# A change to a kernel

A Trainium2 kernel in raw Bass. Each change is traced through the code before it is run; then its result is given, and at the end why.

## The inputs

From the reference program:

~~~python
D_MODEL = 1024
BATCH = 1
SEQ = 2048
DEPTH = 1
CHUNK = 64
Q_BLOCK = 128
MIX_WIDTH = D_MODEL
DIFF_WIDTH = MIX_WIDTH // 2
HGRN_WIDTH = MIX_WIDTH - DIFF_WIDTH
DIFF_HEAD_DIM = 64
DIFF_HEADS = DIFF_WIDTH // (2 * DIFF_HEAD_DIM)
HGRN_EXPAND = 128
HGRN_HEADS = HGRN_WIDTH // HGRN_EXPAND
HGRN_DK = HGRN_EXPAND
HGRN_DV = HGRN_WIDTH // HGRN_HEADS
D_FF = ((8 * D_MODEL + 3 * 256 - 1) // (3 * 256)) * 256
NORM_EPS = 1e-6
IN_WIDTHS = (
    2 * DIFF_HEADS * DIFF_HEAD_DIM,
    2 * DIFF_HEADS * DIFF_HEAD_DIM,
    DIFF_HEADS * 2 * DIFF_HEAD_DIM,
    HGRN_HEADS * HGRN_DK,
    HGRN_HEADS * HGRN_DK,
    HGRN_HEADS * HGRN_DV,
    HGRN_HEADS * HGRN_DV,
)
D_IN = sum(IN_WIDTHS)
SPLIT_POINTS = tuple(int(v) for v in np.cumsum(IN_WIDTHS)[:-1])
kernel_name = "hymba_diffattn_hgrn2_trunk"
_drawn_inputs = setup_inputs
def setup_inputs(seed: int = 0) -> dict:
    key = jax.random.key(seed)
    ks = jax.random.split(key, 17)
    def normal(k, shape, scale):
        return jax.random.normal(k, shape, jnp.float32) * scale
    return {
        "x": normal(ks[0], (BATCH, SEQ, D_MODEL), 1.0),
        "attn_norm_g": 1.0 + normal(ks[1], (DEPTH, D_MODEL), 0.02),
        "w_in": normal(ks[2], (DEPTH, D_MODEL, D_IN), D_MODEL ** -0.5),
        "q_norm_g": 1.0 + normal(ks[3], (DEPTH, DIFF_HEAD_DIM), 0.02),
        "k_norm_g": 1.0 + normal(ks[4], (DEPTH, DIFF_HEAD_DIM), 0.02),
        "lambda_q1": normal(ks[5], (DEPTH, DIFF_HEAD_DIM), 0.1),
        "lambda_k1": normal(ks[6], (DEPTH, DIFF_HEAD_DIM), 0.1),
        "lambda_q2": normal(ks[7], (DEPTH, DIFF_HEAD_DIM), 0.1),
        "lambda_k2": normal(ks[8], (DEPTH, DIFF_HEAD_DIM), 0.1),
        "subln_g": 1.0 + normal(ks[9], (DEPTH, 2 * DIFF_HEAD_DIM), 0.02),
        "lower_bounds": normal(ks[10], (DEPTH, HGRN_HEADS * HGRN_DK), 0.1),
        "hgrn_norm_g": 1.0 + normal(ks[11], (DEPTH, HGRN_DV), 0.02),
        "w_out": normal(ks[12], (DEPTH, MIX_WIDTH, D_MODEL), MIX_WIDTH ** -0.5),
        "ffn_norm_g": 1.0 + normal(ks[13], (DEPTH, D_MODEL), 0.02),
        "w_gate": normal(ks[14], (DEPTH, D_MODEL, D_FF), D_MODEL ** -0.5),
        "w_up": normal(ks[15], (DEPTH, D_MODEL, D_FF), D_MODEL ** -0.5),
        "w_down": normal(ks[16], (DEPTH, D_FF, D_MODEL), D_FF ** -0.5),
    }
def setup_inputs(seed=0):
    import zlib
    import numpy as np
    out = dict(_drawn_inputs(seed))
    spreads = {}
    factors = {'q_norm_g': 4.432,
     'k_norm_g': 5.52,
     'lambda_q1': 8.0,
     'lambda_k2': 2.952,
     'subln_g': 4.934,
     'hgrn_norm_g': 6.869,
     'ffn_norm_g': 4.325}
    for name, (base, spread) in spreads.items():
        noise = np.random.default_rng([zlib.crc32(name.encode()), seed]).standard_normal(out[name].shape)
        drawn = base * np.exp(spread * noise) if base else spread * noise
        out[name] = __import__('jax').numpy.asarray(drawn.astype(out[name].dtype))
    for name, factor in factors.items():
        out[name] = (out[name] * factor).astype(out[name].dtype)
    return out
~~~

## The kernel

This version passes the check below. Parts that the changes do not touch are left out, as marked.

~~~python
import math
from contextlib import ExitStack
import concourse.bass as bass
from concourse import mybir
P = 128
D = 1024
SEQ = 2048
DH = 64
HEADS = 4
W = 512
D_FF = 2816
EPS = 1e-6
LINE = 512
LAM_INIT = 0.8 - 0.6
TB = 512
BLOCKS = SEQ // TB
SUB = TB // P
HGRN_LEVELS = P.bit_length() - 1
KS = D // P
UC = 256
UT = UC // P
HALF_SLABS = KS // 2
FS = D_FF // P
OPERANDS = 7
AT_B11, AT_T2, AT_T4, AT_T3, AT_T1, AT_B21, AT_B22 = range(OPERANDS)
AT_A11, AT_S2, AT_A22, AT_S3, AT_S1, AT_A12, AT_S4, AT_A21 = range(OPERANDS + 1)
# ... lines 27 to 33 left out
    def __init__(self, sem, credit=0):
        self.sem, self.credit = sem, credit
# ... lines 36 to 49 left out
    def sb(self, name, shape, dt=F32):
        gap = -Alloc.used % LINE
        if gap and math.prod(shape[1:]) * 4 >= LINE:
            self.place(f"{name}_gap", [P, gap // 4], F32)
        return self.place(name, shape, dt)
    def bank(self, name):
        return self.ctx.enter_context(self.nc.psum_tensor(f"{self.prefix}_{name}", [P, 512], F32))
    def sem(self, name):
        return self.ctx.enter_context(self.nc.semaphore(f"{self.prefix}_{name}"))
# ... lines 59 to 102 left out
def sum_quadrants(nc, pool, f, made, done):
    nc.gpsimd.tensor_tensor(f[:, AT_S1], f[:, AT_A21], f[:, AT_A22], ALU.add).then_inc(made, 1)
    nc.gpsimd.tensor_tensor(f[:, AT_S3], f[:, AT_A11], f[:, AT_A21], ALU.subtract).then_inc(made, 1)
    pool.wait_ge(made, done + 1)
    nc.gpsimd.tensor_tensor(f[:, AT_S2], f[:, AT_S1], f[:, AT_A11], ALU.subtract).then_inc(made, 1)
    pool.wait_ge(made, done + 3)
    nc.gpsimd.tensor_tensor(f[:, AT_S4], f[:, AT_A12], f[:, AT_S2], ALU.subtract).then_inc(made, 1)
# ... lines 110 to 123 left out
def load_operand(sp, source, dst, sem):
    sp.dma_start(dst[:].bitcast(F32), source).then_inc(sem, 16)
# ... lines 126 to 128 left out
        self.shared, self.lent = shared, lent
# ... lines 130 to 144 left out
        self.full = a.sb("full", [P, OPERANDS + 1, HALF_SLABS, P])
# ... lines 146 to 175 left out
def project(nc, x, attn_g, w_in, q_g, k_g, ident, pair_sel, eps, out, masks, early, lambdas, subln_g, hgrn_g, w_out,
# ... lines 177 to 180 left out
    UNITS = 2 * len(ORDER)
    TOTAL = BLOCKS * UNITS
# ... lines 183 to 191 left out
    with ExitStack() as ctx:
# ... lines 193 to 238 left out
        first_hi_made = a.sem("first_hi_made")
# ... lines 240 to 274 left out
        def _(sp):
# ... lines 276 to 300 left out
            def load_early():
# ... lines 302 to 311 left out
                sp.dma_start(early.g_col[:], subln_g.rearrange("(p o) -> p o", o=1)).then_inc(early.small_in, 16)
                sp.dma_start(early.rg_col[:], hgrn_g.rearrange("(p o) -> p o", o=1)).then_inc(early.small_in, 16)
# ... lines 314 to 360 left out
        def _(pool):
            make_level_masks(nc, pool, masks, mask_work, mask_step)
            pool.wait_ge(mask_step, 4 * masks.shape[1])
            for i in range(HALF_SLABS):
                pool.wait_ge(piece_in, 16 * (i + 1))
                nc.gpsimd.tensor_tensor(mask_work[:], b22, b12, ALU.subtract).then_inc(piece_made, 1)
                pool.wait_ge(piece_made, 4 * i + 1)
                nc.gpsimd.tensor_tensor(b12, b12, b11, ALU.subtract).then_inc(piece_made, 1)
                pool.wait_ge(piece_made, 4 * i + 2)
                nc.gpsimd.tensor_tensor(b22, b22, b12, ALU.subtract).then_inc(piece_made, 1)
                pool.wait_ge(piece_made, 4 * i + 3)
                nc.gpsimd.tensor_tensor(b21, b22, b21, ALU.subtract).then_inc(piece_made, 1)
        @block.scalar
        def _(act):
            def split_w(n):
# ... lines 376 to 380 left out
                nc.scalar.activation(w_hi[n % 2][:], w_raw[n % 2][:], ACT.Copy).then_inc(w_hi_made, 1)
# ... lines 382 to 388 left out
            def root_x(nb, tiles):
                act.wait_ge(squares_made, nb * SUB + tiles.stop)
                nc.scalar.activation(x_rms[:, tiles], x_sumsq[:, tiles], ACT.Sqrt, bias=eps[:], scale=1.0 / D).then_inc(x_rms_made, 1)
            def first_h_high(half, s):
                act.wait_ge(first_turned, half * KS + s // 2 * 2 + 2)
                src = first_banks[half][s // 2][:, s % 2 * 2 * P:(s % 2 + 1) * 2 * P]
                nc.scalar.activation(h_hi[0][:, s, half * 2 * P:(half + 1) * 2 * P], src, ACT.Copy,
                                     scale=g_col[:, s:s + 1]).then_inc(first_hi_made, 1)
            def h_high(nb, s):
                act.wait_ge(slab_turned, (nb - 1) * KS + s + 1)
                nc.scalar.activation(h_hi[nb % 2][:, s, :], turned[s % 2][:], ACT.Copy, scale=g_col[:, s:s + 1]).then_inc(h_hi_made, 1)
# ... lines 400 to 410 left out
            def finish(gi):
                first, second = stage[gi % 2]
                if kind(gi) in (Q, K):
                    T = QK_GROUPS.index(gi) * SUB
                    for t in range(SUB):
# ... lines 416 to 420 left out
                        nc.scalar.activation(qk_rms[:, t, :], qk_sumsq[:, t, :], ACT.Sqrt, bias=eps[:], scale=1.0 / DH).then_inc(rms_made, 1)
# ... lines 422 to 424 left out
                for t in range(SUB):
# ... lines 426 to 431 left out
                    else:
                        nc.scalar.activation(first[:, t, :], prod[t][:], ACT.Copy).then_inc(tile_read, 1)
# ... lines 434 to 466 left out
        def _(dve):
            def split_w(n):
                dve.wait_ge(w_hi_made, n + 1)
                nc.vector.tensor_tensor(w_lo[n % 2][:], w_raw[n % 2][:], w_hi[n % 2][:].bitcast(F32), ALU.subtract).then_inc(w_lo_made, 1)
# ... lines 471 to 476 left out
            def first_h_low(half, s):
                dve.wait_ge(first_hi_made, half * KS + s // 2 * 2 + 2)
                src = first_banks[half][s // 2][:, s % 2 * 2 * P:(s % 2 + 1) * 2 * P]
                tok = slice(half * 2 * P, (half + 1) * 2 * P)
                nc.vector.scalar_tensor_tensor(out=h_lo[0][:, s, tok], in0=src, scalar=g_col[:, s:s + 1],
                                               in1=h_hi[0][:, s, tok].bitcast(F32), op0=ALU.mult,
                                               op1=ALU.subtract).then_inc(first_lo_made, 1)
            def h_low(nb, s):
                dve.wait_ge(h_hi_made, (nb - 1) * KS + s + 1)
                nc.vector.scalar_tensor_tensor(out=h_lo[nb % 2][:, s, :], in0=turned[s % 2][:], scalar=g_col[:, s:s + 1],
                                               in1=h_hi[nb % 2][:, s, :].bitcast(F32), op0=ALU.mult,
                                               op1=ALU.subtract).then_inc(h_lo_made, 1)
# ... lines 489 to 500 left out
            def finish(gi):
                first, second = stage[gi % 2]
                if kind(gi) in (Q, K):
                    T = QK_GROUPS.index(gi) * SUB
                    for t in range(SUB):
                        dve.wait_ge(sq_made, T + t + 1)
                        nc.vector.tensor_reduce(qk_sumsq[:, t, :], qk_sq[t % 2][:].rearrange("p (h n) -> p h n", n=DH), AX.X,
                                                ALU.add).then_inc(sums_made, 1)
# ... lines 509 to 552 left out
        def _(pe):
# ... lines 554 to 578 left out
            for n in range(TOTAL):
                b, u = divmod(n, UNITS)
                gi, half = n // 2, n % 2
                hi, lo, wh, wl = h_hi[b % 2], h_lo[b % 2], w_hi[half], w_lo[half]
# ... lines 583 to 585 left out
                for t in range(SUB):
# ... lines 587 to 594 left out
                    for k in range(KH):
                        s = half * KH + k
                        start, stop = s == 0, s == KS - 1
                        if kind(gi) in (HQ, HF):
                            pe.matmul(prod[t][:], wh[:, k, tile], hi[:, s, :], start=start, stop=False)
                            pe.matmul(prod[t][:], wh[:, k, tile], lo[:, s, :], start=False, stop=False)
                            last = pe.matmul(prod[t][:], wl[:, k, tile], hi[:, s, :], start=False, stop=stop)
                        else:
                            pe.matmul(prod[t][:], hi[:, s, tile], wh[:, k, :], start=start, stop=False)
                            pe.matmul(prod[t][:], hi[:, s, tile], wl[:, k, :], start=False, stop=False)
                            last = pe.matmul(prod[t][:], lo[:, s, tile], wh[:, k, :], start=False, stop=stop)
                    if half:
                        last.then_inc(tile_done, 1)
                    elif t == SUB - 1:
# ... lines 609 to 612 left out
                        turn_norm(gi - 1, t - 1)
                        turn_norm(gi - 1, t)
# ... lines 615 to 621 stand in the diff
    HALF = HEADS // 2
    HC = HALF * CH
# ... lines 624 to 630 left out
    STEPS = SEQ // P
    TOTAL = HEADS * STEPS
# ... lines 633 to 640 left out
    CHUNKS = SEQ // 512 + HEADS
# ... lines 642 to 680 left out
    assert all(len(runs[s, 0]) == len(runs[s, 1]) for s in range(TOTAL))
# ... lines 682 to 685 left out
    LAST_CHUNKS = (0, *range(TURNS, CHUNKS), *range(1, TURNS))
    LATE_CHUNKS = LAST_CHUNKS[2:]
# ... lines 688 to 693 stand in the diff
        return h * CHUNKS + order_of(h).index(c)
    def chunks_at(s):
# ... lines 696 to 699 left out
        if 0 < h < HEADS and 0 <= first < CHUNKS:
# ... lines 701 to 704 left out
    for s in range(TOTAL + 2):
        if 1 <= s <= TOTAL:
# ... lines 707 to 711 left out
    with ExitStack() as ctx:
# ... lines 713 to 760 left out
        q_in = [early.q_in, a.sem("q_in1")]
        k_first_in = [early.k_in, a.sem("k_first_in1")]
# ... lines 763 to 783 left out
        rf_in, rqk_in = early.rf_in, early.rqk_in
# ... lines 785 to 793 left out
        r_gated = r.sem("gated")
        r_rms_made = r.sem("rms_made")
# ... lines 796 to 803 stand in the diff
            if h < HEADS - 1:
                return stage[n % STAGES][:]
            m, at = divmod(n - h * CHUNKS, TURNS)
            return expo[TOTAL % 2][:, m, at * 512:(at + 1) * 512]
# ... lines 808 to 815 left out
        def runs_of(t, side, m, right):
            return half(t, side).rearrange("p (n s j) -> p n s j", s=2, j=1 << m)[:, :, right, :]
        def factor(side, m, right):
# ... lines 819 to 822 left out
        def _(sp):
# ... lines 824 to 833 left out
            def load_tokens(tile, name, b, sem):
                sp.dma_start(tile[:], mid[name][b * TB:(b + 1) * TB, :].rearrange("(c p) n -> p c n", p=P)).then_inc(sem, 16)
            def store(h, c):
# ... lines 837 to 842 left out
                sp.dma_start(dst, staged_at(h, c)).then_inc(last_stored[c > 0] if h == HEADS - 1 else stored[n % STAGES], 16)
# ... lines 844 to 850 left out
            for h in range(HEADS):
                last = h == HEADS - 1
                if not last:
# ... lines 854 to 860 left out
                    load_features(sp, mid["hf"], h + 1, rf[:], rf_in)
                step_scored(h, GROUP - 1)
                load_q(h, 2)
                if h:
                    for c in range(CHUNKS):
# ... lines 866 to 868 left out
                step_scored(h, 2 * GROUP - 1)
                load_q(h, 3)
# ... lines 871 to 877 stand in the diff
                    sp.wait_ge(fill_done, filled(h, fill_at("k", 1, CH - 1)))
                    load_features(sp, mid["hk"], h + 1, rk[:], rqk_in)
# ... lines 880 to 882 left out
                    load_features(sp, mid["hq"], h + 1, rq[:], rqk_in)
# ... lines 884 to 887 left out
            for c in LAST_CHUNKS:
                store(HEADS - 1, c)
                if c == 0:
                    sp.wait_ge(fill_done, filled(HEADS - 1, len(FILLS) - 1))
                    for b in range(STAGES):
# ... lines 893 to 899 stand in the diff
                src = whole[m][:] if m else rf[:].rearrange("p h n -> p (h n)")
                src = src.rearrange("p (n s) -> p n s", s=2)
# ... lines 902 to 914 left out
            for h in range(HEADS):
# ... lines 916 to 932 left out
                if h + 1 < HEADS:
# ... lines 934 to 937 left out
                        product(h + 1, m)
# ... lines 939 to 946 stand in the diff
                b = s % 2
# ... lines 948 to 951 left out
            def take_group(s, g):
# ... lines 953 to 957 left out
                nc.scalar.activation(wt[k % WT][:, 0:n], turned[slot % 2][:, 0:n], ACT.Copy).then_inc(slot_taken, 1)
            def take_chunk(h, c):
                slot, n = SLOT["f", h, c], chunk_number(h, c)
                act.wait_ge(slot_turned, slot + 1)
                if h == HEADS - 1:
                    act.wait_ge(slot_turned, SLOT["w", TOTAL - 2, groups_of(TOTAL - 2) - 1] + 1)
# ... lines 964 to 966 left out
                nc.scalar.activation(staged_at(h, c), turned[slot % 2][:], ACT.Copy, scale=col[:]).then_inc(slot_taken, 1)
                act.wait_ge(slot_taken, slot + 1)
                act.sem_inc(staged, 1)
            def read_output(s):
                h, j = divmod(s, STEPS)
                act.wait_ge(group_used, WEIGH[s, groups_of(s) - 1] + 1)
                nc.scalar.activation(o_all[h % 2][:, j, :], out_bank[:, 0:P], ACT.Copy, scale=inv[:, s % 2, 0:1]).then_inc(o_read, 1)
# ... lines 974 to 977 left out
            def read_fill(h, n):
# ... lines 979 to 982 left out
                if kind == "k":
                    nc.scalar.activation(k_tok[:, c].rearrange("p h n -> p (h n)"), fill_bank[:], ACT.Copy).then_inc(fill_read, 1)
# ... lines 985 to 989 left out
                nc.scalar.activation(ro[:, c], fill_bank[:], ACT.Copy).then_inc(fill_read, 1)
            def take_row_roots(h, first, end):
                act.wait_ge(o_squared, h * STEPS + end)
                nc.scalar.activation(o_rms[:, first:end], o_sumsq[:, first:end], ACT.Sqrt, bias=eps[:], scale=1.0 / P).then_inc(o_rms_made, 1)
            def take_roots(h, rows):
                act.wait_ge(r_summed, (h + 1) * CH)
                nc.scalar.activation(ro_rms[:], ro_sumsq[:].rearrange("p c h -> p (c h)"), ACT.Sqrt, bias=eps[:], scale=1.0 / C).then_inc(r_rms_made, 1)
                take_row_roots(h, 0, rows)
            def normalise(h, c):
                if c < TURNS:
                    act.wait_ge(o_rrms_made, h + 1)
                    for t in range(c * GROUP, (c + 1) * GROUP):
                        nc.scalar.activation(o_all[h % 2][:, t, :], o_all[h % 2][:, t, :], ACT.Copy, scale=o_rrms[:, t:t + 1]).then_inc(o_normed, 1)
                else:
# ... lines 1004 to 1006 left out
                    for t in range(CH):
                        part = ro[:, t, head * C:(head + 1) * C]
                        at = t * HEADS + head
                        nc.scalar.activation(part, part, ACT.Copy, scale=ro_rrms[:, at:at + 1]).then_inc(r_scaled, 1)
            act.wait_ge(chain, 2)
            nc.scalar.activation(lam_exps[:], lam_dots[:], ACT.Exp).then_inc(lam_exp_made, 1)
            for s in range(TOTAL + 2):
# ... lines 1014 to 1031 left out
                        read_fill(h, 2 * j + 1)
                for g in groups[2:]:
# ... lines 1034 to 1039 stand in the diff
                    take_chunk(head, c)
                for head, c in chunks_at(s + 1) if s < TOTAL else ():
                    normalise(head, c)
        @block.vector
        def _(dve):
# ... lines 1045 to 1057 left out
            def combine(s):
                b, n_runs = s % 2, len(runs[s, 0])
                dve.wait_ge(exp_made, runs_through(s, 1))
                nc.vector.tensor_reduce(total[:, b, :], row_sum[:, b, :, 0:n_runs], AX.X, ALU.add).then_inc(total_made, 1)
# ... lines 1062 to 1068 left out
                nc.vector.scalar_tensor_tensor(out=expo[b][:, 0, 0:n], in0=expo[b][:, 1, 0:n], scalar=ratio[:, b:b + 1],
                                               in1=expo[b][:, 0, 0:n], op0=ALU.mult, op1=ALU.add).then_inc(combined, 1)
            def read_fill(h, n):
# ... lines 1072 to 1076 left out
                if kind == "diagonal":
                    nc.vector.tensor_tensor(rscore[:, side * HALF + at], src.rearrange("p (c t) -> p c t", t=C),
                                            ident[:].unsqueeze(1).to_broadcast([P, CH, C]), ALU.mult).then_inc(fill_read, 1)
# ... lines 1080 to 1087 left out
                else:
# ... lines 1089 to 1097 left out
                    nc.vector.tensor_reduce(ro_sumsq[:, at], ro_sq[:].rearrange("p (h n) -> p h n", n=C), AX.X, ALU.add).then_inc(r_summed, 1)
# ... lines 1099 to 1129 left out
            for n in range(2):
                nc.vector.tensor_tensor_reduce(out=lams[:, 2 * n, :], in0=lams[:, 2 * n, :], in1=lams[:, 2 * n + 1, :], scale=1.0,
                                               scalar=0.0, op0=ALU.mult, op1=ALU.add, accum_out=lam_dots[:, n:n + 1]).then_inc(chain, 1)
            nc.vector.tensor_scalar(g_col[:], g_col[:], 1.0 - LAM_INIT, None, ALU.mult).then_inc(chain, 1)
            dve.wait_ge(lam_exp_made, 1)
            nc.vector.tensor_tensor(neg_lam[:], lam_exps[:, 1:2], lam_exps[:, 0:1], ALU.subtract).then_inc(chain, 1)
            dve.wait_ge(chain, 4)
            nc.vector.tensor_scalar(neg_lam[:], neg_lam[:], -LAM_INIT, None, ALU.add).then_inc(chain, 1)
            dve.wait_ge(chain, 5)
            for s in range(TOTAL + 2):
                h, j = divmod(s, STEPS)
                live = s < TOTAL
# ... lines 1142 to 1144 left out
                if 1 <= s <= TOTAL:
# ... lines 1146 to 1154 left out
                if s == LAST_ROOTS:
                    invert_roots(HEADS - 1, EARLY_ROWS)
# ... lines 1157 to 1165 stand in the diff
                j = s % STEPS
                q, b = slice(j % GROUP * P, (j % GROUP + 1) * P), s // GROUP % 2
                for n, (bank, key, width) in enumerate(runs[s, m]):
# ... lines 1169 to 1172 left out
                    for k in range(key, key + width, 512):
# ... lines 1174 to 1176 left out
                        keys = k_rest[:, m, k - TB:k - TB + wide] if k >= TB else k_first[s // STEPS % 2][:, m, 0:wide]
# ... lines 1178 to 1265 left out
            for s in range(TOTAL + 2):
# ... lines 1267 to 1296 left out
                    if g + 2 in groups:
                        turn(s - 1, g + 2)
# ... lines 1299 to 1305 stand in the diff
    GROUPS = OUT_GROUPS + 2 * PER_HALF
    STARTS = (0, OUT_GROUPS, OUT_GROUPS + PER_HALF)
# ... lines 1308 to 1313 left out
    with ExitStack() as ctx:
        a = Alloc(nc, ctx, "feed")
# ... lines 1316 to 1322 stand in the diff
        ff_sum = ahead.ff_sum
        t3 = a.sb("t3", [P, HALF_SLABS * P])
# ... lines 1325 to 1334 left out
        full_in = [first_full_in, a.sem("full_in")]
        b_in = [*first_b_in, *(a.sem(f"b_in{i}") for i in range(len(first_b), OPERANDS))]
# ... lines 1337 to 1342 stand in the diff
        b_lo_made = a.sem("b_lo_made")
        prod_done = a.sem("prod_done")
# ... lines 1345 to 1359 left out
        t_made = a.sem("t_made")
        quads_stored = a.sem("quads_stored")
# ... lines 1362 to 1367 stand in the diff
            return g in STARTS
        def closes_set(g):
# ... lines 1370 to 1395 left out
        def _(sp):
# ... lines 1397 to 1403 left out
            def load_b(n, i):
                if n:
                    sp.wait_ge(prod_done, OPERANDS * (STARTS[n] - 1) + i + 1)
# ... lines 1407 to 1425 left out
            def store_quads(p):
                sp.wait_ge(slab_read, 2 * HALF_SLABS * (p + 1))
# ... lines 1428 to 1442 left out
            def store_sums(g):
                sp.wait_ge(ff_summed, 4 * (ups_before(g) + 1))
# ... lines 1445 to 1450 stand in the diff
            for g in range(GROUPS):
                p = turns(g)
                for pos in range(OPERANDS):
                    if closes_set(g) and pos:
                        load_b(set_of(g) + 1, pos)
# ... lines 1456 to 1475 left out
                    if g == GROUPS - 1 and pos == 2:
                        sp.wait_ge(a_lo_made, 3 * (GROUPS - 1))
                        ahead.load_pieces(sp, w_down, (0, 1))
                        sp.wait_ge(prod_done, OPERANDS * g + 1)
# ... lines 1480 to 1492 left out
        def _(pool):
# ... lines 1494 to 1496 left out
            def differences(p):
                b11, b12, b21, b22 = (results[1][:, n, :] for n in range(4))
                pool.wait_ge(slab_read, 2 * HALF_SLABS * (p + 1))
                if p:
                    pool.wait_ge(t_stored, 16 * 4 * p)
                nc.gpsimd.tensor_tensor(t3[:], b22, b12, ALU.subtract).then_inc(t_made, 1)
                pool.wait_ge(t_made, 4 * p + 1)
                nc.gpsimd.tensor_tensor(b12, b12, b11, ALU.subtract).then_inc(t_made, 1)
                pool.wait_ge(t_made, 4 * p + 2)
                pool.wait_ge(quads_stored, 16 * 3 * (p + 1))
                nc.gpsimd.tensor_tensor(b22, b22, b12, ALU.subtract).then_inc(t_made, 1)
                pool.wait_ge(t_made, 4 * p + 3)
                nc.gpsimd.tensor_tensor(b21, b22, b21, ALU.subtract).then_inc(t_made, 1)
            def ff_sums(g):
                done = 4 * ups_before(g)
                pool.wait_ge(used, 4 * (g + 1))
# ... lines 1513 to 1521 stand in the diff
                    differences(turns(g))
# ... lines 1523 to 1525 left out
        def _(act):
            def high(g, batch):
                first, end, sums, after = ((0, 2, 3, 2), (2, 4, 3, 4), (4, 7, 4, 7))[batch]
# ... lines 1529 to 1538 stand in the diff
                else:
                    act.wait_ge({TILE12: c12_made, TILE21: c21_made, TILE22: c22_made}[tile], g + 1)
# ... lines 1541 to 1547 left out
            def copy_first(g):
                act.wait_ge(prod_done, OPERANDS * g + 1)
# ... lines 1550 to 1552 left out
                elif is_up(g):
# ... lines 1554 to 1557 left out
                nc.scalar.activation(c21(g), x_bank[g % 2][:], ACT.Copy).then_inc(s1_made, 1)
            def root(p, f, tile):
                n = 2 * p + f
                act.wait_ge(used, 4 * p + tile + 1)
                if p:
                    act.wait_ge(slab_turned, HALF_SLABS * p)
                nc.scalar.activation(h_tok[:, f, :], x_tok[:, f, :], ACT.Square, accum_out=sumsq[:, n:n + 1]).then_inc(squared, 1)
                act.wait_ge(squared, 2 * p + 2 - f)
                nc.scalar.activation(rms[:, n:n + 1], sumsq[:, n:n + 1], ACT.Sqrt, bias=eps[:], scale=1.0 / D).then_inc(rms_made, 1)
            def scale(p, f):
                n = 2 * p + f
                act.wait_ge(rrms_made, 2 * p + 2 - f)
                nc.scalar.activation(h_tok[:, f, :], x_tok[:, f, :], ACT.Copy, scale=rrms[:, n:n + 1]).then_inc(h_scaled, 1)
            def read_slab(p, s):
                act.wait_ge(slab_turned, HALF_SLABS * p + s + 1)
# ... lines 1573 to 1575 left out
                src = turned[s % 2][:].rearrange("p (k f n) -> p k f n", k=2, n=P)
                for k in range(2):
# ... lines 1578 to 1584 stand in the diff
            for g in range(GROUPS):
                p = turns(g)
                for pos in range(OPERANDS):
                    if pos == 0:
# ... lines 1589 to 1594 left out
                        if not opens_set(g):
# ... lines 1596 to 1625 left out
                    if closes_set(g) and pos in EARLY:
                        high_b(set_of(g) + 1, EARLY[pos])
                if opens_set(g):
                    high(g + 1, 1)
            act.wait_ge(prod_done, OPERANDS * (GROUPS - 1) + 2)
            for c, part in enumerate(ahead.parts):
                act.wait_ge(ahead.f_in[c], 16)
                nc.scalar.activation(ahead.f_hi[:, part, :], ahead.f_raw[:, part, :], ACT.Copy).then_inc(ahead.f_hi_made, 1)
            act.wait_ge(ahead.w_in[0], 16)
            nc.scalar.activation(ahead.w_hi, ahead.w_raw[0][:, 0, 0:512], ACT.Copy).then_inc(ahead.w_hi_made, 1)
        @block.vector
        def _(dve):
            def low(g, batch):
                first, end = ((0, 2), (2, 4), (4, 7))[batch]
                dve.wait_ge(a_hi_made, 3 * g + batch + 1)
# ... lines 1641 to 1648 stand in the diff
                else:
                    dve.wait_ge({TILE12: c12_made, TILE21: c21_made, TILE22: c22_made}[tile], g + 1)
                if g < OUT_GROUPS:
                    f, t = PLACE[tile]
                    dst = x_tok[:, f, t * TB:(t + 1) * TB]
                    dve.wait_ge(x_in[f], 16 * (g + 1))
                    nc.vector.tensor_tensor(dst, result(g, tile), dst, ALU.add).then_inc(used, 1)
                elif not is_up(g):
# ... lines 1657 to 1665 left out
            def make_u2(g):
                dve.wait_ge(prod_done, OPERANDS * g + 2)
# ... lines 1668 to 1672 left out
                nc.vector.tensor_tensor(c12(g), y_bank[:], c21(g), ALU.add).then_inc(u2_made, 1)
            def make_v2(g):
                dve.wait_ge(prod_done, OPERANDS * g + 4)
# ... lines 1676 to 1680 left out
                nc.vector.tensor_tensor(c22(g), y_bank[:], c21(g), ALU.add).then_inc(v2_made, 1)
            def make_c21(g):
                dve.wait_ge(v2_made, g + 1)
                nc.vector.tensor_tensor(c21(g), c22(g), z_bank[:], ALU.subtract).then_inc(c21_made, 1)
            def make_c22(g):
                dve.wait_ge(prod_done, OPERANDS * g + 5)
                dve.wait_ge(c21_made, g + 1)
                nc.vector.tensor_tensor(c22(g), v_bank[:], c22(g), ALU.add).then_inc(c22_made, 1)
            def make_c12(g):
                dve.wait_ge(prod_done, OPERANDS * g + 7)
                dve.wait_ge(u2_made, g + 1)
                nc.vector.tensor_tensor(c12(g), v_bank[:], c12(g), ALU.add).then_inc(c12_made, 1)
# ... lines 1693 to 1699 left out
            def low_ahead():
                dve.wait_ge(prod_done, OPERANDS * (GROUPS - 1) + 3)
                for c, part in enumerate(ahead.parts):
                    dve.wait_ge(ahead.f_hi_made, c + 1)
                    nc.vector.tensor_tensor(ahead.f_lo[:, part, :], ahead.f_raw[:, part, :], ahead.f_hi[:, part, :].bitcast(F32),
                                            ALU.subtract).then_inc(ahead.f_lo_made, 1)
# ... lines 1706 to 1712 stand in the diff
            for g in range(GROUPS):
                p = turns(g)
                for pos in range(OPERANDS):
                    if pos == 0:
# ... lines 1717 to 1726 left out
                        if not opens_set(g):
# ... lines 1728 to 1760 left out
        def _(pe):
            def right(side, n, s):
                if n:
                    return side.rearrange("p (t s n) -> p t s n", s=HALF_SLABS, n=P)[:, :, s, :]
                return side[:, s * TB:(s + 1) * TB].rearrange("p (t n) -> p t n", n=P)
            def turn_slab(p, s):
                if s == 0:
                    pe.wait_ge(h_scaled, 2 * (p + 1))
                if HALF_SLABS * p + s >= 2:
                    pe.wait_ge(slab_read, 2 * (HALF_SLABS * p + s - 1))
                for k in range(2):
                    slab = k * HALF_SLABS + s
                    for f in range(2):
                        at = (2 * k + f) * P
                        last = pe.transpose(turned[s % 2][:, at:at + P], h_tok[:, f, slab * P:(slab + 1) * P], ident[:])
                last.then_inc(slab_turned, 1)
            for g in range(GROUPS):
                n, p = set_of(g), turns(g)
                banks = (x_bank[g % 2], y_bank, z_bank, v_bank)
                for pos in range(OPERANDS):
                    dst = banks[BANK_OF[pos]][:].rearrange("p (t n) -> p t n", n=P)
# ... lines 1782 to 1789 stand in the diff
                        pe.wait_ge(v2_made, g)
                    elif pos == 2 and g:
                        pe.wait_ge(c21_made, g)
                    elif pos == 3:
                        pe.wait_ge(u2_made, g + 1)
                    elif pos == 4 and g:
                        pe.wait_ge(c12_made, g)
                    elif pos == 5:
                        pe.wait_ge(s1_made, g + 1)
# ... lines 1799 to 1805 stand in the diff
                    last.then_inc(prod_done, 1)
                    if p is not None and pos in turned_after(g):
# ... lines 1808 to 1810 left out
def down(nc, ff, w_down, x_mid, y, stored, ahead):
    PAIRS = SEQ // P // 2
    SLABS = FS // 2
    COLS = 512
    B11, B21, T2, T3, T4, T1, B22 = range(OPERANDS)
    STEPS = OPERANDS * PAIRS
    PIECES = OPERANDS * SLABS
# ... lines 1818 to 1825 left out
    with ExitStack() as ctx:
# ... lines 1827 to 1849 left out
        left, right = slice(0, COLS), slice(COLS, D)
# ... lines 1851 to 1924 left out
        def _(pool):
            def sums(i):
# ... lines 1927 to 1932 left out
                if o == T3:
                    nc.gpsimd.tensor_tensor(b22, b22, b12, ALU.subtract).then_inc(w_summed, 1)
                if o in (T1, T2, T4):
                    nc.gpsimd.tensor_tensor(b12, b12, b11, ALU.subtract).then_inc(w_summed, 1)
                if o == T4:
                    nc.gpsimd.tensor_tensor(b22, b22, b21, ALU.subtract).then_inc(w_summed, 1)
                if o in (T2, T4):
                    pool.wait_ge(w_summed, done + SUMS[o] - 1)
                    nc.gpsimd.tensor_tensor(b22, b22, b12, ALU.subtract).then_inc(w_summed, 1)
# ... lines 1942 to 1945 left out
        def _(act):
            def split_w(i):
# ... lines 1948 to 1955 left out
                nc.scalar.activation(w_hi[o % 2][k], w_raw[i % RAWS][:, j, cols], ACT.Copy).then_inc(w_hi_made, 1)
            def split_f(n):
                for c, part in enumerate(PARTS):
# ... lines 1959 to 1961 left out
                    nc.scalar.activation(f_hi[n % 2][:, part, :], f_raw[n % 2][:, part, :], ACT.Copy).then_inc(f_hi_made, 1)
            def copy_first(q):
                act.wait_ge(tile_done, q + 1)
                nc.scalar.activation(v2[q], prod[q][:], ACT.Copy).then_inc(first_copied, 1)
# ... lines 1966 to 1975 left out
        def _(dve):
            def split_w(i):
# ... lines 1978 to 1980 left out
                nc.vector.tensor_tensor(w_lo[o % 2][k], w_raw[i % RAWS][:, j, cols], w_hi[o % 2][k].bitcast(F32),
                                        ALU.subtract).then_inc(w_lo_made, 1)
            def split_f(n):
                for c, part in enumerate(PARTS):
                    dve.wait_ge(f_hi_made, len(PARTS) * n + c + 1)
                    nc.vector.tensor_tensor(f_lo[n % 2][:, part, :], f_raw[n % 2][:, part, :],
                                            f_hi[n % 2][:, part, :].bitcast(F32), ALU.subtract).then_inc(f_lo_made, 1)
            def add_kept(n):
# ... lines 1989 to 1993 left out
                nc.vector.tensor_tensor(x_tile[e % OUTS][:], x_tile[e % OUTS][:], kept, ALU.add).then_inc(x_added, 1)
            def evict(n):
# ... lines 1996 to 2013 left out
                if o == T4:
                    nc.vector.tensor_tensor(dst, other, prod[q][:], ALU.subtract).then_inc(evicted, 1)
                else:
                    nc.vector.tensor_tensor(dst, prod[q][:], other, ALU.add).then_inc(evicted, 1)
# ... lines 2018 to 2031 left out
        def _(pe):
            for n in range(STEPS):
                o, q = divmod(n, PAIRS)
                hi, lo, wh, wl, dst = f_hi[n % 2], f_lo[n % 2], w_hi[o % 2], w_lo[o % 2], prod[q][:]
# ... lines 2036 to 2050 left out
def hybrid_trunk_kernel(nc, x, attn_norm_g, w_in, q_norm_g, k_norm_g, lambda_q1, lambda_k1, lambda_q2, lambda_k2,
# ... lines 2052 to 2054 left out
    mid = {
# ... lines 2056 to 2060 left out
    mix = scratch("mix", (D, SEQ))
    x_mid = scratch("x_mid", (SEQ, D))
    out_operands = scratch("out_operands", (OPERANDS, P, HALF_SLABS * TB))
    operands = scratch("operands", (2, OPERANDS, P, HALF_SLABS * TB))
    ff = scratch("ff", (OPERANDS, P, SEQ // P // 2, FS // 2, P))
    with ExitStack() as ctx:
        a = Alloc(nc, ctx, "all")
        ident, ones = (a.sb(n, [P, P]) for n in ("ident", "ones"))
        pair_sel = a.sb("pair_sel", [P, 2])
# ... lines 2070 to 2076 stand in the diff
            lending = Alloc(nc, whole, "lend")
# ... lines 2078 to 2084 stand in the diff
                last_spent = project(nc, x[0], attn_norm_g[0], w_in[0], q_norm_g[0], k_norm_g[0], ident, pair_sel, eps, mid, masks,
# ... lines 2086 to 2095 stand in the diff
_OUTS = [((1, 2048, 1024), 'float32')]
def kernel(**inputs):
# ... lines 2098 to 2114 left out
~~~

## The check

Each version is built for the chip and then run in the instruction-level simulator with its race detector on. The run must end, and the outputs must be finite and agree with the reference within bounds. A version can fail by a data race, a semaphore race, a deadlock, NaN or inf, wrong values, a read of memory that it has not written, or a refusal by the build. The simulator fills memory that was never written with NaN and refuses most reads of bytes that still belong to an earlier tile. The race detector takes semaphore waits and drains, with what follows from them, as order. Queue order serves between TensorE's matmuls and transposes, except in the row-tile case below; on another engine it does not order a compute instruction's write after an earlier compute instruction's read, whatever the distance. It also counts as data races, when nothing orders them, two engines on one PSUM bank and 32-partition quadrant, reads included; two matmuls from different row tiles of one tiling mode into one bank and quadrant; and two Pool instructions in which different Q7 cores both read or both write the same 16 partitions, the cores being counted from each operand's start partition. A wait on an engine's compute instruction covers its earlier compute instructions. Most reads of SBUF or PSUM bytes last written under another tensor's name are refused, padding included.

## Change 1, to the kernel above

~~~diff
--- before.py
+++ after.py
@@ -615,7 +615,7 @@
                     if b + 1 < BLOCKS and t < len(SLABS.get(u, ())):
                         turn_slab(b + 1, SLABS[u][t])
         return stored[1].num
-def mix_tokens(nc, mid, ident, eps, mask, mix, early, out_operands, first_full, first_full_in, first_b, first_b_in):
+def mix_tokens(nc, mid, ident, eps, mask, mix, early, out_operands, first_full, first_full_in, first_b, first_b_in, first_hi, last_stored):
     C = P
     LEVELS = HGRN_LEVELS
     CH = TB // C
@@ -688,6 +688,7 @@
     LAST_TAKEN = {TOTAL: LAST_CHUNKS[:2], TOTAL + 1: LATE_CHUNKS}
     LAST_ROOTS = TOTAL - 1
     EARLY_ROWS = STEPS - GROUP
+    FIRST_SPLIT = TOTAL - 3
     def order_of(h):
         return LAST_CHUNKS if h == HEADS - 1 else range(CHUNKS)
     def chunk_number(h, c):
@@ -796,8 +797,8 @@
         r_rrms_made = r.sem("rrms_made")
         r_scaled = r.sem("scaled")
         first_summed = a.sem("first_summed")
+        first_hi_made = a.sem("first_hi_made")
         late_scaled = a.sem("late_scaled")
-        last_stored = [a.sem(f"last_stored{b}") for b in range(2)]
         block = ctx.enter_context(nc.Block())
         def staged_at(h, c):
             n = chunk_number(h, c)
@@ -871,7 +872,6 @@
                 if last:
                     sp.wait_ge(group_used, WEIGH[h * STEPS - 1, groups_of(h * STEPS - 1) - 1] + 1)
                     load_operand(sp, out_operands[0], first_b[0], first_b_in[0])
-                    load_operand(sp, out_operands[2], first_b[2], first_b_in[2])
                     step_scored(h, 3 * GROUP - 1)
                     load_operand(sp, out_operands[1], first_b[1], first_b_in[1])
                 if not last:
@@ -893,7 +893,6 @@
                         sp.wait_ge(stored[b], 16 * len(range(b, (HEADS - 1) * CHUNKS, STAGES)))
                     sp.wait_ge(last_stored[0], 16)
                     load_quadrants(sp, mix, 0, first_full, first_full_in)
-            sp.wait_ge(last_stored[1], 16 * (CHUNKS - 1))
         @block.gpsimd
         def _(pool):
             def product(h, m):
@@ -939,8 +938,6 @@
                     pool.wait_ge(fill_read, filled(h, len(FILLS) - 1))
                     product(h + 1, LEVELS - 1)
                 gate(h)
-            pool.wait_ge(first_full_in, 64)
-            sum_quadrants(nc, pool, first_full, first_summed, 0)
         @block.scalar
         def _(act):
             def exponentiate(s, m):
@@ -1034,6 +1031,9 @@
                     take_group(s - 1, g)
                 if 0 < len(groups) <= 2:
                     read_output(s - 1)
+                if s == FIRST_SPLIT:
+                    act.wait_ge(first_b_in[0], 16)
+                    nc.scalar.activation(first_hi, first_b[0].bitcast(F32), ACT.Copy).then_inc(first_hi_made, 1)
                 if s == TOTAL + 1:
                     take_row_roots(HEADS - 1, EARLY_ROWS, STEPS)
                 for head, c in chunks_at(s):
@@ -1157,9 +1157,15 @@
                 if s == TOTAL:
                     for c in LATE_CHUNKS[:-1]:
                         normalise_late(c)
+                    dve.wait_ge(first_hi_made, 1)
+                    nc.vector.tensor_tensor(first_b[0], first_b[0].bitcast(F32), first_hi.bitcast(F32), ALU.subtract)
                 if s == TOTAL + 1:
                     invert_last_roots()
                     normalise_late(LATE_CHUNKS[-1])
+            dve.wait_ge(first_full_in, 64)
+            nc.vector.tensor_tensor(first_full[:, AT_S1], first_full[:, AT_A21], first_full[:, AT_A22], ALU.add).then_inc(first_summed, 1)
+            dve.wait_ge(first_summed, 1)
+            nc.vector.tensor_tensor(first_full[:, AT_S2], first_full[:, AT_S1], first_full[:, AT_A11], ALU.subtract)
         @block.tensor
         def _(pe):
             def score(s, m):
@@ -1299,7 +1305,7 @@
                 for head, c in chunks_at(s):
                     turn_chunk(head, c)
 def feed(nc, x, mix, ffn_g, w_gate, w_up, ident, eps, x_mid, out_operands, operands, ff, first_full, first_full_in,
-         first_b, first_b_in, ahead, w_down):
+         first_b, first_b_in, first_hi, mix_stored, ahead, w_down):
     PAIRS = FS // 2
     OUT_GROUPS = SEQ // P // 2
     PER_HALF = 2 * PAIRS
@@ -1316,7 +1322,7 @@
         full = [first_full, ahead.full[:]]
         a_hi = a.sb("a_hi", [P, OPERANDS, HALF_SLABS, P], F32R)
         a_lo = a.sb("a_lo", [P, OPERANDS, HALF_SLABS, P], F32R)
-        b_hi = [a.sb(f"b_hi{i}", [P, HALF_SLABS * TB], F32R) for i in range(OPERANDS)]
+        b_hi = [first_hi, *(a.sb(f"b_hi{i}", [P, HALF_SLABS * TB], F32R)[:] for i in range(1, OPERANDS))]
         b_lo = [*first_b, *(a.sb(f"b_lo{i}", [P, HALF_SLABS * TB], F32R)[:] for i in range(len(first_b), OPERANDS))]
         results = [a.sb("results0", [P, 4, TB]), ahead.results]
         silu = a.sb("silu", [P, 4, TB])
@@ -1337,6 +1343,7 @@
         gains_in = a.sem("gains_in")
         x_in = [a.sem(f"x_in{f}") for f in range(2)]
         sums_made = a.sem("sums_made")
+        first_sums_made = a.sem("first_sums_made")
         a_hi_made = a.sem("a_hi_made")
         a_lo_made = a.sem("a_lo_made")
         b_hi_made = a.sem("b_hi_made")
@@ -1362,6 +1369,8 @@
         t_stored = a.sem("t_stored")
         ff_summed, stored, ff_sums_stored = ahead.ff_summed, ahead.stored, ahead.ff_sums_stored
         block = ctx.enter_context(nc.Block())
+        def splits_through(n, i):
+            return OPERANDS * n + i
         def set_of(g):
             return sum(1 for s in STARTS[1:] if g >= s)
         def opens_set(g):
@@ -1445,6 +1454,7 @@
                 store_ff_sums(sp, ff, g - OUT_GROUPS, ahead)
             for i in range(len(first_b), OPERANDS):
                 load_b(0, i)
+            sp.wait_ge(mix_stored, 16 * (2 * HEADS - 1))
             load_a(1)
             load_x(0)
             sp.dma_start(g_col[:], ffn_g.rearrange("(s p) -> p s", p=P), allow_slow_non_contiguous=True).then_inc(gains_in, 16)
@@ -1513,9 +1523,12 @@
                 if done:
                     pool.wait_ge(ff_sums_stored, 16 * done)
                 sum_ff(nc, pool, ahead, done)
+            f = full[0]
+            nc.gpsimd.tensor_tensor(f[:, AT_S3], f[:, AT_A11], f[:, AT_A21], ALU.subtract).then_inc(first_sums_made, 1)
+            nc.gpsimd.tensor_tensor(f[:, AT_S4], f[:, AT_A12], f[:, AT_S2], ALU.subtract).then_inc(first_sums_made, 1)
             for g in range(GROUPS):
                 if opens_set(g):
-                    pool.wait_ge(b_lo_made, OPERANDS * (set_of(g) + 1) - 1)
+                    pool.wait_ge(b_lo_made, splits_through(set_of(g), OPERANDS - 2))
                 if g + 1 < GROUPS:
                     sums(g + 1)
                 if turns(g) is not None:
@@ -1529,10 +1542,12 @@
                 if g:
                     act.wait_ge(sums_made, 4 * (g - 1) + sums)
                     act.wait_ge(prod_done, OPERANDS * (g - 1) + after)
+                elif batch:
+                    act.wait_ge(first_sums_made, batch)
                 nc.scalar.activation(a_hi[:, first:end], full[g % 2][:, first:end], ACT.Copy).then_inc(a_hi_made, 1)
             def high_b(n, i):
                 act.wait_ge(b_in[i], 16 * (n + 1))
-                nc.scalar.activation(b_hi[i][:], b_lo[i].bitcast(F32), ACT.Copy).then_inc(b_hi_made, 1)
+                nc.scalar.activation(b_hi[i], b_lo[i].bitcast(F32), ACT.Copy).then_inc(b_hi_made, 1)
             def sigmoid(g, tile):
                 if tile == TILE11:
                     act.wait_ge(prod_done, OPERANDS * g + 6)
@@ -1578,7 +1593,6 @@
                     slab = k * HALF_SLABS + s
                     nc.scalar.activation(quads[:, k, :, s, :], src[:, k], ACT.Copy, scale=g_col[:, slab:slab + 1]).then_inc(slab_read, 1)
             high(0, 0)
-            high_b(0, 0)
             high_b(0, 1)
             high(0, 1)
             high_b(0, 2)
@@ -1641,8 +1655,8 @@
                 nc.vector.tensor_tensor(a_lo[:, first:end], full[g % 2][:, first:end], a_hi[:, first:end].bitcast(F32),
                                         ALU.subtract).then_inc(a_lo_made, 1)
             def low_b(n, i):
-                dve.wait_ge(b_hi_made, OPERANDS * n + i + 1)
-                nc.vector.tensor_tensor(b_lo[i], b_lo[i].bitcast(F32), b_hi[i][:].bitcast(F32), ALU.subtract).then_inc(b_lo_made, 1)
+                dve.wait_ge(b_hi_made, splits_through(n, i))
+                nc.vector.tensor_tensor(b_lo[i], b_lo[i].bitcast(F32), b_hi[i].bitcast(F32), ALU.subtract).then_inc(b_lo_made, 1)
             def use(g, tile):
                 if tile == TILE11:
                     dve.wait_ge(prod_done, OPERANDS * g + 6)
@@ -1706,7 +1720,6 @@
                 dve.wait_ge(ahead.w_hi_made, 1)
                 nc.vector.tensor_tensor(ahead.w_lo, ahead.w_raw[0][:, 0, 0:512], ahead.w_hi.bitcast(F32), ALU.subtract).then_inc(ahead.w_lo_made, 1)
             low(0, 0)
-            low_b(0, 0)
             low_b(0, 1)
             low(0, 1)
             low_b(0, 2)
@@ -1782,8 +1795,8 @@
                     opens = pos in (0, 1, 2, 4)
                     if pos in (0, 2, 4):
                         pe.wait_ge(a_lo_made, 3 * g + pos // 2 + 1)
-                    if opens_set(g):
-                        pe.wait_ge(b_lo_made, OPERANDS * n + pos + 1)
+                    if opens_set(g) and splits_through(n, pos):
+                        pe.wait_ge(b_lo_made, splits_through(n, pos))
                     if pos == 0 and g >= 2:
                         pe.wait_ge(used, 4 * (g - 2) + TILE11 + 1)
                     elif pos == 1 and g:
@@ -1799,7 +1812,7 @@
                     elif pos == 6:
                         pe.wait_ge(c22_made, g + 1)
                     for s in range(HALF_SLABS):
-                        hi, lo = right(b_hi[pos][:], n, s), right(b_lo[pos], n, s)
+                        hi, lo = right(b_hi[pos], n, s), right(b_lo[pos], n, s)
                         pe.matmul(dst, a_hi[:, pos, s, :], hi, start=opens and s == 0, stop=False, skip_group_check=True)
                         pe.matmul(dst, a_hi[:, pos, s, :], lo, start=False, stop=False, skip_group_check=True)
                         last = pe.matmul(dst, a_lo[:, pos, s, :], hi, start=False, stop=s == HALF_SLABS - 1, skip_group_check=True)
@@ -2070,7 +2083,8 @@
         eps = a.sb("eps", [P, 1])
         y_stored = [a.sem(f"y_stored{b}") for b in range(4)]
         early_in = [a.sem(f"early_{n}_in") for n in ("k", "q", "rf", "rqk", "small")]
-        first_full_in, *first_b_in = (a.sem(f"first_{n}_in") for n in ("full", "b0", "b1", "b2"))
+        first_full_in, *first_b_in = (a.sem(f"first_{n}_in") for n in ("full", "b0", "b1"))
+        last_stored = [a.sem(f"last_stored{b}") for b in range(2)]
         ahead_sems = [a.sem(f"ahead{n}") for n in range(Ahead.sems_needed())]
         make_constants(nc, ident, pair_sel, ones, eps)
         with ExitStack() as whole:
@@ -2078,7 +2092,7 @@
             shared = lending.sb("shared", [P, 2, HEADS * TB])
             lent = lending.sb("lent", [P, 3, HALF_SLABS * TB], F32R)
             first_full = shared[:].rearrange("p a (b s n) -> p (a b) s n", s=HALF_SLABS, n=P)
-            first_b = [lent[:, i, :] for i in range(3)]
+            first_b, first_hi = [lent[:, i, :] for i in range(2)], lent[:, 2, :]
             with ExitStack() as both:
                 early = First(Alloc(nc, both, "early"), early_in, shared, lent)
                 masks = Alloc(nc, both, "level").sb("masks", [P, HGRN_LEVELS, HEADS // 2 * TB // 2], mybir.dt.uint8)
@@ -2086,10 +2100,11 @@
                                      early, (lambda_q1[0], lambda_k1[0], lambda_q2[0], lambda_k2[0]), subln_g[0], hgrn_norm_g[0],
                                      w_out[0], out_operands)
                 nc.gpsimd.sem_clear(range(ahead_sems[-1].num + 1, last_spent + 1))
-                mix_tokens(nc, mid, ident, eps, masks, mix, early, out_operands, first_full, first_full_in, first_b, first_b_in)
+                mix_tokens(nc, mid, ident, eps, masks, mix, early, out_operands, first_full, first_full_in, first_b, first_b_in,
+                           first_hi, last_stored)
             ahead = Ahead(Alloc(nc, whole, "ahead"), ahead_sems, shared, lent)
             feed(nc, x[0], mix, ffn_norm_g[0], w_gate[0], w_up[0], ident, eps, x_mid, out_operands, operands, ff, first_full,
-                 first_full_in, first_b, first_b_in, ahead, w_down[0])
+                 first_full_in, first_b, first_b_in, first_hi, last_stored[1], ahead, w_down[0])
             down(nc, ff, w_down[0], x_mid, out[0], y_stored, ahead)
 _INS = ['x', 'attn_norm_g', 'w_in', 'q_norm_g', 'k_norm_g', 'lambda_q1', 'lambda_k1', 'lambda_q2', 'lambda_k2',
         'subln_g', 'lower_bounds', 'hgrn_norm_g', 'w_out', 'ffn_norm_g', 'w_gate', 'w_up', 'w_down']
~~~

### Trace

1. Hunks in order.
- `mix_tokens` gains `first_hi, last_stored`; `FIRST_SPLIT = TOTAL - 3` is 61.
- `first_hi_made` is added, and `last_stored` comes from outside.
- SP in the mixer no longer loads `first_b[2]` and loses its final `sp.wait_ge(last_stored[1], 16 * (CHUNKS - 1))`.
- Pool in the mixer loses `sum_quadrants`.
- ACT copies `first_b[0]` into `first_hi` at s = 61. DVE subtracts at s = 64, then makes S1 and S2 at the end.
- `feed`: `b_hi[0]` becomes `first_hi`, `b_lo[2]` is now allocated there, and `first_sums_made` and `splits_through` appear. SP waits on `mix_stored` before `load_a(1)`.
- Pool in `feed` makes S3 and S4. ACT and DVE drop split 0, and the PE and Pool counts shift.
- Top level: `first_b` is `lent` slots 0 and 1, `first_hi` is slot 2, and one load semaphore is dropped.

2. Does the early split read loaded bytes, and can it deadlock? SP for h = 3 passes `step_scored(h, 2 * GROUP - 1)` (s = 55), `load_q(3, 3)` and the `group_used` wait for s = 47, then loads `first_b[0]`. Q block 3 serves steps 60 to 63, so scoring step 60 already needs the preceding SP load. At s = 61 ACT waits `first_b_in[0]` at 16, and nothing between those loads depends on s = 61. There is no cycle.

3. Is slot 2 of `lent` free when ACT writes `first_hi`? The old code sent a DMA to that slot after the same `group_used` wait. ACT now inherits that wait through `first_b_in[0]`. DVE waits `first_hi_made` 1 before overwriting `first_b[0]`, so ACT's read is ordered. Both operands lie in SBUF, and the F32R outputs with F32 bitcasts match the former `high_b` and `low_b`. This closes.

4. DVE's subtract and its S2 have no increment. Who orders them for `feed`? PE skips its wait at n = 0, pos = 0, since `splits_through(0, 0)` is 0. It still waits `a_lo_made` 1, incremented by `low(0, 0)`, a later DVE instruction. A wait on an engine's compute instruction covers its earlier compute instructions, so `b_lo[0]` is covered. `first_hi` is covered through the DVE wait on `first_hi_made`. ACT's `high(0, 0)` reads S2 and Pool reads S2 across the block boundary. The old code had the same need for Pool's unwaited S4, so the boundary orders engine work; its implementation is not printed.

5. Quadrant sums. DVE waits `first_full_in` 64, writes S1 (slot 4), waits `first_summed` 1 and writes S2 (slot 1). Pool in `feed` writes S3 (slot 3) with count 1 and S4 (slot 6) with count 2. `high(0, 0)` reads slots 0:2, A11 and S2. `high(0, 1)` reads 2:4 after count 1, and `high(0, 2)` reads 4:7 after count 2. The arithmetic agrees with `sum_quadrants`. Pool's two operations span all 128 partitions from the same start and do not depend on each other. Could a later load into `full[0]` catch Pool still reading A21? S3 is finished before `a_hi_made` 2; the waits in `load_a` are left out.

6. Split counts. `high_b(0, 1)` makes `b_hi_made` 1, and `splits_through(0, 1)` is 1. Through i = 6 it is 6. Set 1, i = 0 gives 7, and the function gives 7. For set 2, i = 3 the function gives 17, against 6 + 7 + 4 = 17 increments. Pool's old wait was 7(n + 1) - 1, through i = 5. The new one is 7n + 5, which is again i = 5. PE pos 6 of set 0 waits 6, the last increment of that set. These counts close.

7. Operand identity. `b_in` has two lent semaphores, then new ones from i = 2. `for i in range(len(first_b), OPERANDS)` now loads 2, which replaces the removed load. `right` slices or rearranges an access pattern for `b_hi` as it already did for `b_lo`. One 8 KiB tensor leaves and one enters, so the main sum is level. At the tail, slot 2 now holds `b_hi[0]`, dead after product 1 of the last group, earlier than the old `b_lo[2]`.

8. Semaphores. `last_stored` is allocated before `ahead_sems`, so the clear starting at `ahead_sems[-1].num + 1` does not reach it. Seven stores with c > 0 give 112. CHUNKS is 4 + 4 = 8 and `2 * HEADS - 1` is 7, so the new wait also asks for 112. No partial count is read.

9. The DRAM side of the moved wait. `load_a(1)` is the first printed `feed` load of `mix`, and it follows the 112 wait. Group 0 was loaded after `last_stored[0]` reached 16, as before. That side closes.

10. What about the SBUF side of those seven stores? For h = 3 their source is `expo[TOTAL % 2][:, m, at * 512:(at + 1) * 512]`, that is `expo[0]`. Positions 1 to 7 cover bytes 2048 to 16383 of that 16 KiB per partition. `expo` belongs to `mix_tokens` and is released when its `ExitStack` closes. The removed wait was the one that held SP in the block until the reads were complete. SP's drain is not completion of SP's DMAs: the Trainium skill's DMA page gives the completion semaphore as the ordering for a transfer, and says that DMAs through one engine or queue are not ordered.

11. Which `feed` writes precede or bypass the new wait? `load_b(0, i)` for i = 2 to 6 writes 40 KiB of `b_lo`, issued by SP before the wait. ACT's `high(0, 0)` writes `a_hi` with no SP dependence. `a_lo` follows it. `high_b(0, 1)` waits only `b_in[1]`, already loaded in the mixer, and later `b_hi` writes wait the unguarded loads. `copy_first(0)` writes a results quadrant after products that need no `mix_stored`. Roughly: a_hi 14, a_lo 14, b_hi 48, b_lo 40 and results 8 KiB, about 124 KiB of reused space. Guarded writes are those behind `load_a(1)` and `load_x(0)`: `ahead.full` (16 KiB), `x_tok` and what derives from it.

12. Does `expo[0]` overlap an unguarded tensor? The allocation lines of `expo` and the full order inside `Ahead` are left out. `shared` and `lent` stay live, taking 40 KiB, and `feed` with `ahead` takes most of the remainder of about 208 KiB. `ahead.full` starts where `early` started, so it mainly covers `early` and `masks`, which precede `mix_tokens` tensors. The 14 KiB source is therefore more likely under the operand arrays than under guarded buffers, but the address is not established.

13. Weighing. The split counts, sums and early split hold. The riskiest access is a `feed` write into released `expo[0]` bytes while the late stores still read them; the line `sp.wait_ge(mix_stored, 16 * (2 * HEADS - 1))` stands after five loads and outside ACT's and DVE's opening work. A favourable layout would let it pass. The forecast is a data race, with real doubt left by the hidden addresses.

Verdict before the run: it fails with a data race (chance of passing: 45 in 100).

### Result

The version failed with a data race.

~~~text
RaceCondition: Single-core race (core 0)
WRITE(feed_b_hi1) without proper synchronization with prior op READ(att_expo0) that updates all_last_stored1 to 80, but this WRITE only waited on all_last_stored1 >= 0. The prior op is SDMA packets on HWDGE queue of SP (qSPDynamicHW) engines 0,1,2,3,4,5,6,7,8,9,10,11,12,13,14,15 (#288 on engine 0).
Prior Instruction I-5242 :  SP DMACopy wait:S[att_staged]>=30 out=[dt.float32@mix_set+786944:[[2048, 128], [1, 512]]] in=[dt.float32@att_expo0_set+2560:[[4096, 128], [1, 512]]] queue=qSPDynamicHW mode=Copy oob_is_err=True cce_op=AluOpType.bypass single_packet=False ant_dge_precooked=True  update:S[all_last_stored1]+=16
Current Instruction I-13844 : ACT Activation wait:S[all_first_b1_in]>=16 out=[dt.float32r@feed_b_hi1_set:[[2048, 128], [1, 2048]]] in=[dt.float32@lend_lent_set+2048:[[6144, 128], [1, 2048]], 0, 1, 0] func=ActivationFunctionType.Copy  update:S[feed_b_hi_made]++1
~~~

## Trying a fix

Steps 10 and 11 found this fault: `high_b(0, 1)`, waiting only `all_first_b1_in`, writes `feed_b_hi1` over `att_expo0` while its fifth late store (80 = 5 * 16) may still read. The fix puts ACT's opening writes and SP's unguarded loads behind `mix_stored` at 112; `place` is left out.

~~~diff
--- before.py
+++ after.py
@@ -1453,7 +1453,7 @@
                 sp.wait_ge(ff_summed, 4 * (ups_before(g) + 1))
                 store_ff_sums(sp, ff, g - OUT_GROUPS, ahead)
+            sp.wait_ge(mix_stored, 16 * (2 * HEADS - 1))
             for i in range(len(first_b), OPERANDS):
                 load_b(0, i)
-            sp.wait_ge(mix_stored, 16 * (2 * HEADS - 1))
             load_a(1)
             load_x(0)
@@ -1593,4 +1593,5 @@
                     slab = k * HALF_SLABS + s
                     nc.scalar.activation(quads[:, k, :, s, :], src[:, k], ACT.Copy, scale=g_col[:, slab:slab + 1]).then_inc(slab_read, 1)
+            act.wait_ge(mix_stored, 16 * (2 * HEADS - 1))
             high(0, 0)
             high_b(0, 1)
~~~

ACT and SP each wait for all seven stores, 112, before their printed SBUF writes in `feed`. DVE's `low(0, 0)` inherits this through `a_hi_made`, and Pool's loop through `b_lo_made`; Pool's opening sums touch only `first_full`. The stores were issued in the mixer, so neither wait closes a cycle. No count or space changes. The early split and sums remain. A left-out wait on the shifted counts is the main remaining risk. Chance of passing: 85 in 100.

The patched version passed the check.

The run confirms that ordering `feed`'s opening writes after all seven late stores clears the reported race; the patched version was not run on a chip. The patch cures the fault but may order more than needed: moving SP's five loads and guarding `high(0, 0)` rest on a guess at the left-out `place`, neither tested alone. It gives up overlap of those loads and ACT's opening work with the stores.

## Why change 1 failed

The deciding rule comes from the DMA page of the Trainium skill: the full completion count shows that all of a transfer's data has landed, so its reads are over too. Before the change, `sp.wait_ge(last_stored[1], 16 * (CHUNKS - 1))` held SP in the mixer's block until the late stores had finished with `expo`. On a chip the store could pick up split weights instead of mixer output and put wrong data into `mix`; how often is not run.

The trace in hindsight. The forecast was right. Step 10 decided it with the deleted wait, and step 11 named the reported writer among its candidates. The last clause of step 10 leaves out one order: within one ring, a later packet's write comes after an earlier packet's read. That does not order ACT's write after a store's read. Step 12 rested on left-out allocation lines and a likelihood; the message settles it for `feed_b_hi1`. The message names none of step 11's other candidates: the failing run reported one pair, and the patched version orders the `a_hi`, `a_lo` and `b_lo` writes after the stores as well, so its pass does not show which of them overlapped.

To carry over. When the wait for the last stores moves from the end of one phase into the next, check every engine's writes into released memory, not only the queue that carries the wait or the loads of the stored data.
